# A change to a kernel

A Trainium2 kernel in raw Bass. Each change is traced through the code before it is run; then its result is given, and at the end why.

## The inputs

From the reference program:

~~~python
D_MODEL = 2048
BATCH = 1
SEQ = 256
DEPTH = 1
BRANCH_WIDTH = 1024
N_BRANCH = 3
GLA_HEADS = 4
GLA_DK = 128
GLA_DV = 256
GLA_RANK = 16
GLA_TAU = 16.0
GLA_CHUNK = 64
SWA_Q_HEADS = 16
SWA_KV_HEADS = 2
SWA_HEAD_DIM = 64
SWA_WINDOW = 128
MOBA_HEADS = 8
MOBA_HEAD_DIM = 128
MOBA_BLOCK = 256
MOBA_TOPK = 3
MOBA_Q_CHUNK = 16
DEEPNORM_ALPHA = (2 * DEPTH) ** 0.25
DEEPNORM_BETA = (8 * DEPTH) ** -0.25
LN_EPS = 1e-5
RMS_EPS = 1e-6
IN_SPLITS = (
    GLA_HEADS * GLA_DK, GLA_HEADS * GLA_DK, GLA_HEADS * GLA_DV, GLA_RANK, BRANCH_WIDTH,
    SWA_Q_HEADS * SWA_HEAD_DIM, SWA_KV_HEADS * SWA_HEAD_DIM, SWA_KV_HEADS * SWA_HEAD_DIM, BRANCH_WIDTH,
    MOBA_HEADS * MOBA_HEAD_DIM, MOBA_HEADS * MOBA_HEAD_DIM, MOBA_HEADS * MOBA_HEAD_DIM, BRANCH_WIDTH,
    N_BRANCH * D_MODEL,
)
VALUE_SEGMENTS = (2, 7, 11)
D_IN = sum(IN_SPLITS)
_first_inputs = first_inputs
_narrow_inputs = first_inputs
MIX_WIDTH = D_MODEL
CONV_CH = MIX_WIDTH // 2
CONV_GROUPS = 8
CHUNK = 64
def setup_inputs(seed=0):
    out = dict(first_inputs(seed))
    for name, value in second_inputs(seed + 1).items():
        if name != "x":
            out[name + "_2"] = value
    for name, value in third_inputs(seed + 2).items():
        if name != "x":
            out[name + "_3"] = value
    return out
def setup_inputs(seed=0):
    import zlib
    import numpy as np
    out = dict(_drawn_inputs(seed))
    spreads = {}
    factors = {'swa_sinks': 3.647, 'b_i_3': 6.288}
    for name, (base, spread) in spreads.items():
        noise = np.random.default_rng([zlib.crc32(name.encode()), seed]).standard_normal(out[name].shape)
        drawn = base * np.exp(spread * noise) if base else spread * noise
        out[name] = __import__('jax').numpy.asarray(drawn.astype(out[name].dtype))
    for name, factor in factors.items():
        out[name] = (out[name] * factor).astype(out[name].dtype)
    return out
~~~

## The kernel

This version passes the check below. Parts that the changes do not touch are left out, as marked.

~~~python
import math
from contextlib import ExitStack, contextmanager
import concourse.bass as bass
from concourse import mybir
import numpy as np
F32 = mybir.dt.float32
F32R = mybir.dt.float32r
I32 = mybir.dt.int32
ALU = mybir.AluOpType
ACT = mybir.ActivationFunctionType
AX = mybir.AxisListType.X
ds = bass.ds
P = 128
S = 256
D = 2048
KT = D // P
# ... lines 17 to 24 left out
G_H, G_RANK, G_TAU = 4, 16, 16.0
# ... lines 26 to 54 left out
R_DWW, R_DWB, R_CLG, R_CLB = 0, 31, 32, 33
R_SCW = 34
R_GLAB = R_SCW + SHORT_W * 3
R_MNG, R_CNG, R_GLAG = R_GLAB + 1, R_GLAB + 2, R_GLAB + 3
R_CM = R_GLAG + 1
T_GDNW = 2
R_ALL = 64
# ... lines 62 to 69 left out
MIXED = (0, 1, 2, 6, 7, 3, 4, 5)
MIXED2 = (4, 5, 0, 1, 2, 3, 6, 7)
# ... lines 72 to 77 stand in the diff
    LEFT = (116, 120, 122, 124, 126, 128, 130, 132, 134, 136, 138, 141)
    VALUES = (121, 123, 137, 139)
# ... lines 80 to 90 left out
class Count:
    def __init__(self):
        self.n, self.i, self.per = {}, None, {}
    def now(self, sem, k=0):
# ... lines 95 to 97 left out
    def next(self, sem, k=1):
        self.now(sem, k)
        return self.now(sem)
# ... lines 101 to 162 left out
def build(nc, I, out):
    plan, widths, landed = plan_weights()
    ctx = ExitStack()
    with ctx:
        free = [-(-nc.sbuf_base // 32) * 32]
        def sb(name, shape, dt=F32, at=None):
            if at is None:
                at = free[0]
                free[0] += -(-4 * int(np.prod(shape[1:])) // 32) * 32
            return nc.alloc_sbuf_tensor_at(name, shape, dt, offset=at)
        def sem(name):
            return ctx.enter_context(nc.semaphore(name))
# ... lines 175 to 178 left out
        x_both = sb("x_both", [P, KT, 2, S], F32R)
        x_hi, x_lo = x_both[:, :, 0], x_both[:, :, 1]
        xT = sb("xT", [P, 2 * KT, S], at=xT_at)
        xtok_at = free[0]
        xtok = sb("xtok", [P, 2, D])
        xtok_r = sb("xtok_r", [P, 2, D], F32R, xtok_at)
        ln_at = free[0]
        ln_gb = sb("ln_gb", [P, 2, D])
        ln_r = sb("ln_r", [P, 2 * D], F32R, ln_at)
        ARENA = 20480
        arena_at = free[0]
        arena = sb("arena", [P, ARENA])
        arena_r = sb("arena_r", [P, ARENA], F32R, arena_at)
        def rounded(name, at, *shape):
            return sb(name, [P, *shape], F32R, arena_at + 4 * at)
        y1_hi, y1_lo = rounded("y1_hi", 10240, 24, S), rounded("y1_lo", 0, 24, S)
        m_hi, m_lo = rounded("m_hi", 16384, KT, S), rounded("m_lo", 6144, KT, S)
        y_hi, y_lo = rounded("y_hi", 4096, KT, S), rounded("y_lo", 0, KT, S)
# ... lines 197 to 204 stand in the diff
        ndist = sb("ndist", [P, 384])
        levels = sb("levels", [P, 7, P])
        colp = sb("colp", [P, 8, R_ALL])
        small_at = free[0]
        small = sb("small", [P, 512])
        small_r = sb("small_r", [P, 512], F32R, small_at)
# ... lines 211 to 215 left out
        ps = ctx.enter_context(nc.psum_tensor("ps", [P, 8, 512], F32))
        def area(at, *shape, of=arena):
            n = int(np.prod(shape))
            assert at + n <= ARENA, (at, shape)
            v = of[:, at:at + n]
            if len(shape) == 2:
                v = v.rearrange("p (a b) -> p a b", b=shape[1])
            elif len(shape) == 3:
                v = v.rearrange("p (a b c) -> p a b c", b=shape[1], c=shape[2])
            return v
        def cols(at, n):
            return small[:, at:at + n]
        eps_ln, eps_rms, one, eps_diff = cols(0, 1), cols(1, 1), cols(2, 1), cols(3, 1)
# ... lines 229 to 259 left out
        gla_mm, gla_used, gla_vec, gla_act, gla_fac, gla_y = (sem(k) for k in (
# ... lines 261 to 277 left out
        sq_ready, ss_ready, root_ready = sem("sq_ready"), sem("ss_ready"), sem("root_ready")
        lam_landed, hid_ready = sem("lam_landed"), sem("hid_ready")
        ba_landed, ba_hi_ready, ba_ready, ba_mm, ba_out = (sem(k) for k in (
# ... lines 281 to 288 stand in the diff
            "tt_ready", "t_turned", "t_ready", "vT_ready", "vb_ready"))
        vn_mm, vn_ready, vb_cut, o_low, o_high, os_act = (sem(k) for k in (
            "vn_mm", "vn_ready", "vb_cut", "o_low", "o_high", "os_act"))
        y2_done, y2_hi = sem("y2_done"), sem("y2_hi")
# ... lines 293 to 299 stand in the diff
        y1 = area(0, 24, S)
# ... lines 301 to 307 left out
        a_sq, a_rn = area(13312, 8, S), area(15360, 4, S)
        a_at = ln_gb[:, 0, 0:4 * 384].rearrange("p (h n) -> p h n", h=4)
        s_q, s_kd, s_v = area(17408, 8, S), area(19456, 2, S), area(20224, 2, P)
        s_kT, s_vT = area(2560, S), area(2816, S, of=arena_r)
# ... lines 312 to 314 left out
        gated_r = area(17408, 2, 2, TW, of=arena_r)
        AT1 = 1536
        y2 = area(0, KT, S)
# ... lines 318 to 327 left out
        c_rows_r = [conv_rows(arena_r, 0), conv_rows(ln_r, 1)]
        ba_w = area(4096, KT, 16)
# ... lines 330 to 335 stand in the diff
        c_v_r = area(8192 + 16 * S, 8, S, of=arena_r)
        d_tt, d_tt_r, d_t = area(8192, 16, P), area(8192, 16, P, of=arena_r), area(10240, 16, P)
        d_vn, d_vb = area(12288, 2, 1024), area(2048, 2, 1024)
        d_l, d_at = area(14336, 8, 384), area(17408, 8, 384)
        d_osq, c_sq = area(8192, 8, S), area(14336, 8, S)
# ... lines 341 to 347 left out
        t_ln = tiny[:, 184:216].rearrange("p (f w t c) -> p f w t c", f=2, w=2, t=2)
# ... lines 349 to 351 left out
        t_gq, t_gw = tiny[:, 216:232].rearrange("p (t c) -> p t c", t=2), tiny[:, 232:233]
# ... lines 353 to 432 left out
        half = lambda v, u: v[64 * u:64 * u + 64]
# ... lines 434 to 446 left out
        def _(sp):
# ... lines 448 to 458 left out
            def rows(c):
                return slice(c * CH * P, (c + 1) * CH * P)
# ... lines 461 to 468 left out
            def parameters(c):
# ... lines 470 to 473 left out
                for dst, src in params[5 * (c - RING):5 * (c - RING) + 5]:
                    sp.dma_start(dst, src).then_inc(par_landed, 16)
# ... lines 476 to 544 left out
        def _(pool):
# ... lines 546 to 552 left out
        def _(pe):
# ... lines 554 to 634 left out
            def project(name, kind, src=stationary(x_hi, x_lo), width=TW, side=None, unroll=False, halves=False, norm=0,
                        late=lambda t: None):
                sec = plan[name]
                for t, u, it in tiles_of(pe, sec, unroll or norm > 0 or side is not None):
                    pe.wait_ge(tile_free[u], sec.tiles[u] + it)
                    tile(kind, u, sec.chunk(u, 0), sec.more(it), sec.chunks, src, width, side=side, halves=halves,
                         normed_next=norm if t == sec.n - 1 else 0, late=late(t))
            def keep_clock(u, times):
                for i in range(times):
                    pe.matmul(ps[:, 2 * u, 0:S], ident, upper[:, 0:S], start=True, stop=True)
# ... lines 645 to 648 left out
            def turn_hidden(it):
                u = 1 - plan["gu"].u0
                pe.wait_ge(staged, turn_count("gu", 0) + it)
                for e in range(4):
                    for h in range(2):
                        o = ps[:, 2 * u + e // 2, (e % 2) * S + h * P:(e % 2) * S + (h + 1) * P]
                        last = pe.transpose(o.bitcast(F32R), p_rows_r[:, h, e * P:(e + 1) * P], ident_r[:])
# ... lines 656 to 661 stand in the diff
                sec, base = plan[name], n.now(xTp_used)
# ... lines 663 to 676 left out
            def in_parts(parts):
                n.now(y_part, 4)
                def src(c, s):
# ... lines 680 to 683 left out
            def turned_tile(name, t):
                rows = list(by_token(name, t))[1]
# ... lines 686 to 737 left out
            def attention_steps(seq):
# ... lines 739 to 744 left out
                for s in range(4 * len(seq) + (8 if late else 6)):
# ... lines 746 to 760 left out
                    if s % 4 == 1 and 0 <= g < len(seq):
# ... lines 762 to 766 left out
                        for u in range(A.outs):
                            pe.wait_ge(probs_ready, at[probs_ready] + outs(g) + u + 1)
                            for c in range(3):
                                last = pe.transpose(ps[:, 6 + u, c * P:(c + 1) * P].bitcast(F32R),
                                                    A.p_r[:, u, c * P:(c + 1) * P], ident_r[:])
# ... lines 772 to 788 left out
                        last.then_inc(o_ready, 1)
# ... lines 790 to 796 stand in the diff
                if A.kind == "mlstm":
# ... lines 798 to 812 left out
            def third_mixers():
# ... lines 814 to 834 left out
                pe.matmul(ps[:, 7, 6:12], upper[:, 0:P], t_lf[:, 1], start=False, stop=True).then_inc(forget_mm, 1)
# ... lines 836 to 896 left out
            def first_mixers():
# ... lines 898 to 901 left out
                last.then_inc(gla_mm, 1)
                for _ in range(10):
                    yield
                for lv in range(8):
                    pe.wait_ge(gla_fac, lv + 1)
                    b = 4 + 2 * (lv % 2)
                    if lv >= 2:
                        pe.wait_ge(gla_used, lv - 1)
# ... lines 910 to 918 left out
                    last.then_inc(gla_mm, 1)
                    for _ in range(3 if lv < 7 else 2):
                        yield
                pe.wait_ge(gla_fac, 9)
                pe.wait_ge(gla_used, 7)
# ... lines 924 to 928 left out
                last.then_inc(gla_mm, 1)
                yield
                yield
                pe.wait_ge(gla_used, 9)
                for g in range(2):
# ... lines 934 to 939 left out
                    last.then_inc(gla_mm, 1)
# ... lines 941 to 944 left out
                for t in range(2):
                    last = pe.transpose(ps[:, 2 * plan["bkv"].u0, t * P:(t + 1) * P].bitcast(F32R),
                                        s_vT[:, t * P:(t + 1) * P], ident_r[:])
                last.then_inc(kv_turned, 1)
# ... lines 949 to 961 stand in the diff
                    yield
            def second_mixers():
# ... lines 964 to 971 stand in the diff
                        if at == Slots.head(h) + 2:
# ... lines 973 to 989 left out
            def narrow_step(at):
# ... lines 991 to 1003 left out
                if at == Slots.CUM + 1:
                    pe.wait_ge(g_ready, 1)
# ... lines 1006 to 1021 stand in the diff
                    pe.wait_ge(dt_ready, h)
# ... lines 1023 to 1028 left out
            def head_products(h):
                pe.wait_ge(silu2_done, 3 + h // 4)
# ... lines 1031 to 1051 left out
            def turn_values(i):
                f, t = i // 2, i % 2
                b = Slots.banks((1, 2, 9, 10)[i])[2][0]
                pe.wait_ge(silu2_done, 5 + f)
# ... lines 1056 to 1061 left out
            def level_left(j):
                f, lv = Slots.LEVELS[j]
                to = Slots.banks(j)[0][0]
                if j == 0:
                    pe.wait_ge(ln2_ready, 2)
# ... lines 1067 to 1112 left out
            def by_head(b, left, right):
# ... lines 1114 to 1116 left out
                last.then_inc(vn_mm, 1)
            def output_step(at):
# ... lines 1119 to 1129 left out
                if at == 3:
# ... lines 1131 to 1136 left out
                        last = pe.matmul(o[:, P:S], d_vn[:, 1, h * P:(h + 1) * P], d_at[:, h, S:384], start=False, stop=True)
                    last.then_inc(vn_mm, 1)
# ... lines 1139 to 1150 stand in the diff
                    pe.matmul(ps[:, 7, 0:S], ones[:], src, start=True, stop=True).then_inc(norm_mm, 1)
                if at == 2:
                    pe.wait_ge(vb_cut, 1)
# ... lines 1154 to 1240 left out
        def _(act):
            n = Count()
            def link(ins):
                ins.then_inc(act_order, 1)
                act.wait_ge(act_order, n.next(act_order))
# ... lines 1246 to 1281 left out
            def stage(name, t, u):
# ... lines 1283 to 1285 left out
                act.activation(list(by_token(name, t))[0], ps[:, 2 * u:2 * u + 2, :], ACT.Copy).then_inc(staged, 1)
# ... lines 1287 to 1300 left out
            def prime_hidden(name):
                for c in range(AHEAD):
                    s = (plan[name].first + c) % RING
                    act.activation(h_hi[:, s], hid[:, c * CH:(c + 1) * CH, :], ACT.Copy).then_inc(h_primed_hi, 1)
            def take_x(groups):
                for g in groups:
                    act.wait_ge(xTp_ready, n.next(xTp_ready))
# ... lines 1308 to 1321 left out
            def exp_steps(seq):
# ... lines 1323 to 1327 left out
                for s in range(4 * len(seq) + (8 if late else 6)):
                    g, u = (s - 2) // 4, (s - 2) % 4
                    if u < 2 and 0 <= g < len(seq):
# ... lines 1331 to 1335 left out
                        for t, (c0, c1) in enumerate(((0, P), (P, 384))):
# ... lines 1337 to 1341 left out
                            sums = {} if A.kind == "mlstm" else {"accum_out": rsum[e][:, k:k + 1]}
                            last = act.activation(A.p[:, u, c0:c1], A.sm[:, u, c0:c1], ACT.Exp,
                                                  bias=nmax[e][:, k:k + 1], **sums)
                        last.then_inc(exp_done, 1)
                    g = (s - 8) // 4
                    if s % 4 == 0 and 0 <= g < len(seq):
# ... lines 1348 to 1350 left out
                        for u in range(A.outs):
                            act.wait_ge(probsT_ready, at[probsT_ready] + outs(g) + u + 1)
                            act.activation(A.pT[:, u], ps[:, 6 + u, 0:384], ACT.Copy).then_inc(probsT_out, 1)
                    yield
            def third_mixers():
# ... lines 1356 to 1361 left out
                act.activation(t_ef, t_ef, ACT.Ln, bias=one).then_inc(log_ready, 1)
                act.wait_ge(lam_sum, 1)
                act.activation(lam[:, 2:4], lam[:, 0:2], ACT.Exp).then_inc(lam_exp, 1)
# ... lines 1365 to 1385 left out
                for at, _ in enumerate(exp_steps(dif.seq())):
                    if at == 20:
                        act.wait_ge(cut_ready, 1)
                        act.activation(c3_sq[:, 0:3], c3_cut[:, 0:3], ACT.Square, scale=SHRINK).then_inc(sq3_ready, 1)
# ... lines 1390 to 1392 left out
                act.activation(c3_sq[:, 3:4], c3_cut[:, 3:4], ACT.Square, scale=SHRINK).then_inc(sq3_ready, 1)
# ... lines 1394 to 1419 left out
            def hi_part3(ready, a, b):
                if ready is not None:
                    act.wait_ge(y3_ready, ready)
                act.activation(y_hi[:, a:b], y3[:, a:b], ACT.Copy).then_inc(y3_hi, 1)
            def first_mixers():
                for _ in range(3):
                    yield
                act.wait_ge(gla_vec, 1)
                link(act.activation(a_e[:, 0], a_e[:, 0], ACT.Exp))
                act.activation(a_e[:, 0], a_e[:, 0], ACT.Ln, bias=one).then_inc(gla_act, 1)
                for _ in range(6):
                    yield
                for lv in range(8):
                    act.wait_ge(gla_vec, lv + 2)
                    act.activation(a_e[:, lv % 2], a_e[:, lv % 2], ACT.Exp).then_inc(gla_act, 1)
                    for _ in range(3):
                        yield
                for _ in range(5):
                    yield
                act.wait_ge(gla_y, 1)
                act.activation(a_sq[:, 0:4], y1[:, 0:4, :], ACT.Square)
# ... lines 1441 to 1447 stand in the diff
                for p in range(5):
                    hi_part(p)
                    for _ in range((1, 5, 8, 8, 0)[p]):
# ... lines 1451 to 1453 left out
            def hi_part(p):
                if p == 0:
# ... lines 1456 to 1467 stand in the diff
            for g in range(AHEAD):
# ... lines 1469 to 1471 left out
            def at_start(t):
                taken = opening(None)
                def before(c):
                    if t == 0:
                        taken(c)
                    elif c == 6:
                        act.wait_ge(par_landed, 16 * len(params))
                        act.activation(alr_hi, alr_w, ACT.Copy).then_inc(alr_hi_ready, 1)
# ... lines 1480 to 1532 left out
            def cross_half(u):
                act.activation(f_sg[:, u], ps[:, 4 * u:4 * u + 4, S:2 * S], ACT.Copy).then_inc(cross_out, 1)
            def hidden_out(it):
                u = 1 - plan["gu"].u0
                act.wait_ge(turned, turn_count("gu", 0) + it)
                act.activation(hid[:, ds(4 * it, 4) if not isinstance(it, int) else slice(4 * it, 4 * it + 4), :],
                               ps[:, 2 * u:2 * u + 2, :].rearrange("p a (b s) -> p (a b) s", b=2), ACT.Copy).then_inc(tile_free[u], 1)
# ... lines 1540 to 1553 left out
            def ba_rounded():
                act.wait_ge(ba_landed, 16)
                act.activation(ba_hi, ba_w, ACT.Copy).then_inc(ba_hi_ready, 1)
            def conv_inputs(f, side=None):
                sec = plan[f"cvg{f}"]
                for t, u, it in tiles_of(act, sec, True):
# ... lines 1560 to 1563 left out
                    if t == 0:
                        act.activation(c_h[f][:, :, HP:HP + S], v, ACT.Copy).then_inc(tile_free[u], 1)
                    else:
                        act.activation(c_acc[:, 4 * f:4 * f + 4], v, ACT.Sigmoid).then_inc(conv_rows_ready, 1)
            def turned_conv(f):
                u = plan[f"cvg{f}"].taken(1)[0]
                def before(c):
                    if c == 3:
                        act.wait_ge(turned, turn_count(f"cvg{f}", 1))
                        act.activation(c_h[f][:, :, HP:HP + S], ps[:, 2 * u:2 * u + 2, :].rearrange("p a (c s) -> p (a c) s", c=2),
                                       ACT.Copy).then_inc(tile_free[u], 1)
                return before
            def second_mixers():
                for at in range(1000):
                    if at == Slots.GATES + 2:
                        act.wait_ge(gate_pre, 1)
                        act.activation(t_A, gdnA, ACT.Exp)
                        link(act.activation(t_e, t_e, ACT.Exp))
                        act.activation(t_e, t_e, ACT.Ln, bias=one).then_inc(gate_act, 1)
                    if at == Slots.CUM + 2:
                        act.wait_ge(g_ready, 1)
                        act.activation(t_beta, t_lb, ACT.Exp).then_inc(gate_act, 1)
# ... lines 1586 to 1595 stand in the diff
                            unit(f)
                    if at == Slots.TURN[0]:
# ... lines 1598 to 1605 left out
                    for h in range(GD_H):
                        if at == Slots.head(h) + 2:
                            act.wait_ge(dt_ready, h + 1)
                            act.activation(d_dt[:, h % 2], d_dt[:, h % 2], ACT.Exp).then_inc(dt_exp, 1)
# ... lines 1610 to 1612 left out
            def short_silu(t):
                act.wait_ge(conv2_done, t + 1)
                v = c_qkv[:, 4 * t:4 * t + 4]
                act.activation(v, v, ACT.Silu).then_inc(silu2_done, 1)
                if t < 4:
                    act.wait_ge(silu2_done, t + 1)
                    if t >= 2:
                        act.wait_ge(sums2_ready, t - 1)
                    act.activation(d_sq2[:, t % 2], v, ACT.Square).then_inc(sq2_ready, 1)
            def level_middle(j):
# ... lines 1623 to 1625 left out
                act.activation(d_xs[r].rearrange("p a b -> p (a b)"), ps[r, bank, :], ACT.Copy).then_inc(xs_ready, 1)
            def unit(f):
                act.wait_ge(kk_ready, 4 * f + 4)
                act.activation(d_tt[:, 8 * f:8 * f + 8], ident.unsqueeze(1).to_broadcast([P, 8, P]), ACT.Copy).then_inc(unit_ready, 1)
            def copy_turned(f, lv, banks):
                for e, b in enumerate(banks):
                    act.wait_ge(t_turned, Slots.turns(f, lv) - 1 + e)
                    act.activation(d_t[:, 8 * f + 4 * e:8 * f + 4 * e + 4].rearrange("p a b -> p (a b)"), ps[:, b, :],
                                   ACT.Copy).then_inc(t_ready, 1)
            def output_step(at):
                flat = lambda b: ps[:, b:b + 2, :].rearrange("p a s -> p (a s)")
                if at in (1, 3):
                    act.wait_ge(vn_mm, at)
                    act.activation(d_vn[:, at // 2], flat(4), ACT.Copy).then_inc(vn_ready, 1)
                if at == 4:
                    act.wait_ge(vn_mm, 4)
                    act.activation(y2[:, 12:16].rearrange("p a s -> p (a s)"), flat(6), ACT.Copy).then_inc(o_high, 1)
                if at == 5:
                    act.wait_ge(o_high, 1)
# ... lines 1645 to 1659 stand in the diff
            def high_part(a, b, count):
                act.wait_ge(y2_done, count)
                act.activation(y_hi[:, a:b], y2[:, a:b], ACT.Copy).then_inc(y2_hi, 1)
            def conv_norm_step(at):
                if at == 3:
                    act.wait_ge(norm_vec, 2)
                    act.activation(c_sq, c_acc, ACT.Square).then_inc(norm_act, 1)
                if at == 6:
                    act.wait_ge(norm_mm, 2)
                    act.activation(c_sq[:, 0], ps[:, 7, 0:S], ACT.Ln, bias=eps_ln, scale=1.0 / 1024).then_inc(norm_act, 1)
# ... lines 1670 to 1677 stand in the diff
                                              scale=colp[:, t, R_CLG:R_CLG + 1])
                    link(last)
                    act.activation(y_hi[:, 4 * f:4 * f + 4], y2[:, 4 * f:4 * f + 4], ACT.Copy).then_inc(y2_hi, 1)
# ... lines 1681 to 1684 left out
            for t, u, it in tiles_of(act, sec, True):
                splits(sec, u, it, before=None if t else turned_conv(1), side=side, halves=True)
                act.wait_ge(tile_done[u], sec.taken(t)[1])
                if t >= 2:
                    act.wait_ge(conv2_done, t - 1)
                act.activation(c_raw[:, u, :, RP:RP + S], ps[:, 2 * u:2 * u + 2, :].rearrange("p a (c s) -> p (a c) s", c=2),
                               ACT.Copy).then_inc(tile_free[u], 1)
            sec = plan["z"]
            for t, u, it in tiles_of(act, sec, True):
                splits(sec, u, it, side=side, halves=True)
                act.wait_ge(tile_done[u], sec.taken(t)[1])
                act.wait_ge(conv2_done, 6)
# ... lines 1697 to 1717 left out
            def third_rows():
                act.wait_ge(kif_landed, 32)
                act.activation(kif_hi[:], kif_w, ACT.Copy).then_inc(kif_hi_ready, 1)
# ... lines 1721 to 1740 left out
            for t, u, it in tiles_of(act, sec, opens=True, closes=True):
# ... lines 1742 to 1749 left out
                act.activation(v, v, ACT.Relu).then_inc(relu_done, 1)
                act.wait_ge(relu_done, t + 1)
# ... lines 1752 to 1762 left out
        def _(dve):
            n = Count()
            def link(ins):
                ins.then_inc(dve_order, 1)
                dve.wait_ge(dve_order, n.next(dve_order))
# ... lines 1768 to 1771 left out
            def stt(o, a, s, b, op0, op1, **kw):
                return dve.scalar_tensor_tensor(o, a, s, b, op0, op1, **kw)
            pi, pj, px, py = (v.bitcast(I32) for v in (posi, posj, posx, posy))
            dve.wait_ge(pool_made, 2)
            tt(ident_r[:], pi, pj, ALU.is_equal).then_inc(ident_ready, 1)
            def constants():
                dve.memset(eps_ln, LN_EPS)
                dve.memset(eps_rms, RMS_EPS)
# ... lines 1780 to 1783 left out
                for h in range(D_H):
# ... lines 1785 to 1791 stand in the diff
                yield
                for i, (dst, cmp) in enumerate([
# ... lines 1794 to 1796 left out
                    link(tt(dst, pi, pj, cmp))
                    dve.tensor_scalar(dst, dst, NEG, None, ALU.mult)
# ... lines 1799 to 1810 left out
            def take_table():
                dve.wait_ge(tableT_ready, 1)
                dve.tensor_copy(colp[:].rearrange("p t r -> p (t r)"), ps[:, 4, :]).then_inc(table_ready, 1)
# ... lines 1814 to 1858 left out
            def take_x(groups):
                for g in groups:
                    dve.wait_ge(xh_ready, n.next(xh_ready))
                    lo, hi = (v[:, 2 * g:2 * g + 2, :] for v in (x_lo, x_hi))
                    tt(lo, ps[:, 4 + g % 4, :].rearrange("p (a s) -> p a s", a=2), hi.bitcast(F32), ALU.subtract).then_inc(xTp_used, 1)
            def split_y(y, a, b):
                link(dve.tensor_copy(y_hi[:, a:b], y[:, a:b]))
                tt(y_lo[:, a:b], y[:, a:b], y_hi[:, a:b].bitcast(F32), ALU.subtract).then_inc(y_part, 1)
                dve.wait_ge(y_part, n.next(y_part))
# ... lines 1868 to 1900 left out
            def attention_steps(seq, scale, mask, y):
# ... lines 1902 to 1915 left out
                def lowered(g, u):
# ... lines 1917 to 1923 left out
                    else:
# ... lines 1925 to 1936 left out
                        stt(sm, ps[:, 4 + u, 0:384], scale(A), added, ALU.mult, ALU.add).then_inc(logits_used, 1)
# ... lines 1938 to 1947 left out
                def weights(g, u):
# ... lines 1949 to 1951 left out
                    if A.kind == "diff":
# ... lines 1953 to 1958 left out
                        stt(p0[:, P:384], p1[:, P:384], r[:, 3:4], p0[:, P:384], ALU.mult, ALU.add).then_inc(probs_ready, 1)
# ... lines 1960 to 2045 left out
            def third_mixers():
# ... lines 2047 to 2126 left out
                dve.reciprocal(t_root[:, 0:12], t_root[:, 0:12]).then_inc(scale_ready, 1)
# ... lines 2128 to 2191 left out
            def first_mixers():
                yield
                dve.wait_ge(gla_mm, 1)
# ... lines 2195 to 2197 left out
                dve.wait_ge(dve_order, n.next(dve_order, G_H))
                yield
                stt(a_e[:, 0], a_b, -1.0, a_b, ALU.mult, ALU.min).then_inc(gla_vec, 1)
# ... lines 2201 to 2215 left out
                def sides(v, lv):
                    half = 1 << lv
                    v = v.rearrange("p h (c w) -> p (h c) w", w=2 * half)
                    return v[:, :, 0:half], v[:, :, half:2 * half]
                def level_factors(lv):
                    half = 1 << lv
# ... lines 2222 to 2226 left out
                def weigh_level(lv):
# ... lines 2228 to 2231 left out
                    dve.sem_inc(gla_fac, 1)
                def merge_level(lv):
                    dve.wait_ge(gla_mm, lv + 2)
                    b = 4 + 2 * (lv % 2)
                    if lv == 7:
                        dve.tensor_copy(a_at[:, :, P:S], ps[:, b, :].rearrange("p (h s) -> p h s", h=4)).then_inc(gla_used, 1)
# ... lines 2238 to 2245 left out
                    last.then_inc(gla_used, 1)
# ... lines 2247 to 2260 left out
                dve.sem_inc(gla_fac, 1)
# ... lines 2262 to 2265 left out
                for g in range(2):
                    dve.wait_ge(gla_mm, 11 + g)
# ... lines 2268 to 2276 left out
                dve.tensor_copy(s_v[:].rearrange("p a s -> p (a s)"), ps[:, 2 * u, 0:S]).then_inc(tile_free[u], 1)
# ... lines 2278 to 2293 stand in the diff
                                           lambda A: y1[:, 8:16] if A.kind == "swa" else y1[:, 16:24])
                yield
                for p in range(5):
                    lo_part(p)
                    for _ in range((1, 5, 8, 8, 0)[p]):
# ... lines 2299 to 2403 left out
            def whole(u, count):
                dve.wait_ge(cross_out, count)
# ... lines 2406 to 2478 left out
            def narrow_step(at):
# ... lines 2480 to 2487 left out
                if at == Slots.GATES:
# ... lines 2489 to 2491 left out
                    stt(t_e, t_ba, -1.0, t_ba, ALU.mult, ALU.min).then_inc(gate_pre, 1)
                if at == Slots.CUM:
# ... lines 2494 to 2496 left out
                    stt(t_g, t_x, -1.0, t_A.unsqueeze(1).to_broadcast([P, 2, 8]), ALU.mult, ALU.mult).then_inc(g_ready, 1)
# ... lines 2498 to 2502 left out
            def short_step(t, k):
# ... lines 2504 to 2511 left out
                else:
                    last.then_inc(conv2_done, 1)
            def head_gates(f):
                dve.wait_ge(ln2_ready, f + 1)
# ... lines 2516 to 2521 left out
                stt(t_gl[:, :, r], t_ln[:, f, 1], -0.5, t_lb[:, :, r], ALU.mult, ALU.add).then_inc(keys_ready, 1)
                dve.wait_ge(keys_ready, f + 1)
# ... lines 2524 to 2560 left out
                tt(d_vb[:, t, TW * f:TW * f + TW].rearrange("p (h c) -> p h c", h=4), ps[:, b, :].rearrange("p (h c) -> p h c", h=4),
                   t_beta[:, t, 4 * f:4 * f + 4].unsqueeze(2).to_broadcast([P, 4, P]), ALU.mult).then_inc(vb_ready, 1)
# ... lines 2563 to 2569 stand in the diff
                    tt(d_vb[:, 1], d_vb[:, 1], flat(6), ALU.add).then_inc(vb_cut, 1)
                if at == 4:
                    dve.wait_ge(vn_mm, 4)
                    dve.tensor_copy(rows(8, 12), flat(4)).then_inc(o_low, 1)
# ... lines 2574 to 2586 stand in the diff
                if at == 23:
                    low_part(12, 16, 4)
                    dve.wait_ge(y_part, 4)
                    over()
            def gated_z(t):
                u, count = plan["z"].taken(t)
                dve.wait_ge(turned, turn_count("z", t))
                v = y2[:, 8 + 4 * t:12 + 4 * t].rearrange("p (a b) s -> p a (b s)", a=2)
                link(tt(v, v, ps[:, 2 * u:2 * u + 2, :], ALU.mult))
                dve.sem_inc(tile_free[u], 1)
            def low_part(a, b, count):
                dve.wait_ge(y2_hi, count)
                tt(y_lo[:, a:b], y2[:, a:b], y_hi[:, a:b].bitcast(F32), ALU.subtract).then_inc(y_part, 1)
# ... lines 2600 to 2603 left out
            def conv_norm_step(at):
                if at == 3:
                    dve.wait_ge(norm_mm, 1)
# ... lines 2607 to 2619 stand in the diff
                for t, u, it in tiles_of(dve, sec, True):
                    splits(sec, u, it, before=opening(t, "cvg0") if f == 0 else None, side=side, halves=True)
                    if f == 0 and t == 0:
                        for k in range(SHORT_W):
                            last = dve.tensor_copy(scw[:, k, :].rearrange("p (a t) -> p a t", a=3),
                                                   colp[:, :, R_SCW + 3 * k:R_SCW + 3 * k + 3].rearrange("p t a -> p a t"))
# ... lines 2626 to 2710 left out
~~~

## The check

Each version is built for the chip and then run in the instruction-level simulator with its race detector on. The run must end, and the outputs must be finite and agree with the reference within bounds. A version can fail by a data race, a semaphore race, a deadlock, NaN or inf, wrong values, a read of memory that it has not written, or a refusal by the build. The simulator fills memory that was never written with NaN and refuses most reads of bytes that still belong to an earlier tile.

## Change 1, to the kernel above

~~~diff
--- before.py
+++ after.py
@@ -72,6 +72,7 @@
 class Slots:
     BA, BA_OUT, GATES, CUM = 2, 10, 12, 16
     SHORT, BUILD, OUT, CONV = 48, (92, 108), 144, 144
+    SUMS = (58, 74, 89, 105)
     FIRST = (102, 118)
     TURN = (105, 119)
     LEVELS = ((0, 1), (0, 2), (1, 1), (0, 3), (1, 2), (0, 4), (1, 3), (0, 5), (1, 4), (0, 6), (1, 5), (1, 6))
@@ -197,8 +198,9 @@
         h_hi, h_lo = rounded("h_hi", 16384, RING, CH, S), rounded("h_lo", 18432, RING, CH, S)
         ident_r = sb("ident_r", [P, P], F32R)
         ident = ident_r[:].bitcast(F32)
-        ones = sb("ones", [P, P])
+        share = sb("share", [P, P])
         upper = sb("upper", [P, S])
+        ones = upper[:, P:S]
         causal = sb("causal", [P, 384])
         band = sb("band", [P, 384])
         causalT = sb("causalT", [P, 384])
@@ -281,8 +283,8 @@
             "ba_landed", "ba_hi_ready", "ba_ready", "ba_mm", "ba_out", ))
         gate_pre, gate_act, g_ready = (sem(k) for k in (
             "gate_pre", "gate_act", "g_ready", ))
-        conv2_done, silu2_done, sq2_ready, sums2_ready, ln2_ready, keys_ready = (sem(k) for k in (
-            "conv2_done", "silu2_done", "sq2_ready", "sums2_ready", "ln2_ready", "keys_ready"))
+        conv2_done, silu2_done, sq2_ready, sums2_ready, sums2_rows, rows2_turned, ln2_ready, keys_ready = (sem(k) for k in (
+            "conv2_done", "silu2_done", "sq2_ready", "sums2_ready", "sums2_rows", "rows2_turned", "ln2_ready", "keys_ready"))
         x2_ready, dt_ready, dt_exp, kk_ready, built = (sem(k) for k in (
             "x2_ready", "dt_ready", "dt_exp", "kk_ready", "built"))
         tt_ready, t_turned, t_ready, vT_ready, vb_ready = (sem(k) for k in (
@@ -293,7 +295,7 @@
         norm_vec, norm_mm, norm_act, crs_done = (
             sem(k) for k in ("norm_vec", "norm_mm", "norm_act", "crs_done"))
         staged, turned, conv_rows_ready = sem("staged"), sem("turned"), sem("conv_rows_ready")
-        cross_out, gate_silu, up_whole, relu_done = (sem(k) for k in ("cross_out", "gate_silu", "up_whole", "relu_done"))
+        cross_out, relu_done = (sem(k) for k in ("cross_out", "relu_done"))
         wide_order = sem("wide_order")
         unit_ready, xp_ready, xs_ready, yp_ready, inv_ready = (sem(k) for k in (
             "unit_ready", "xp_ready", "xs_ready", "yp_ready", "inv_ready"))
@@ -330,6 +332,7 @@
         ba_both, nar_ba = rounded("ba_both", 4352, KT, 32), area(4864, S)
         ba_hi, ba_lo = ba_both[:, :, 0:16], ba_both[:, :, 16:32]
         d_sq2 = area(4096, 2, 4, S)
+        d_sums, d_sums_r = area(16384, 4, S), area(16384, 4, S, of=arena_r)
         d_xs = area(5120, 8, P // 2)
         d_dt = area(6144, 2, 2, 384)
         c_qkv = area(8192, 24, S)
@@ -656,6 +659,10 @@
                 last.then_inc(turned, 1)
             def turn_out(t):
                 turn("om", t, lambda h, e: e_gate_r[:, t, h, e * P:(e + 1) * P], 3)
+            def sum_rows(o, j, src, start=True, stop=True):
+                return pe.matmul(o[32 * j:32 * j + 32], ones[:, 0:32], src, start=start, stop=stop)
+            def spread_rows(o, j, src):
+                return pe.matmul(o, share[32 * j:32 * j + 32], src[32 * j:32 * j + 32], start=True, stop=True)
             def spread(o, column):
                 return pe.transpose(o.bitcast(F32R), column.to_broadcast([P, P]), ident_r[:])
             def project_opening(name, normed=True, side=None, kind="F", late=lambda t: None, behind_pair=None):
@@ -790,7 +797,7 @@
                     yield
             def inputs_of(A):
                 if A.kind == "swa":
-                    pe.wait_ge(root_ready, n.next(root_ready, 2))
+                    pe.wait_ge(gla_used, 10)
                     pe.wait_ge(tile_free[plan["bkv"].u0], plan["bkv"].taken(0)[1])
                 if A.kind == "moba":
                     taken("cqk")
@@ -949,13 +956,17 @@
                 yield
                 yield
                 pe.wait_ge(sq_ready, n.next(sq_ready))
-                for g in range(2):
-                    for e in range(2):
-                        v = a_sq[:, 4 * g:4 * g + 4, :].rearrange("p (h e) s -> p h e s", e=2)
-                        last = pe.matmul(ps[:, 4 + g, :].rearrange("p (h s) -> p h s", h=2), ones[:], v[:, :, e, :],
-                                         start=(e == 0), stop=(e == 1))
-                    last.then_inc(ss_ready, 1)
-                for _ in range(8):
+                for e in range(2):
+                    for h in range(G_H):
+                        last = sum_rows(ps[:, 4, 0:S], h, a_sq[:, 2 * h + e], start=(e == 0), stop=(e == 1))
+                last.then_inc(ss_ready, 1)
+                for _ in range(3):
+                    yield
+                pe.wait_ge(gla_fac, 10)
+                for h in range(G_H):
+                    last = spread_rows(ps[:, 4 + h, 0:S], h, a_rn[:, 0])
+                last.then_inc(gla_mm, 1)
+                for _ in range(5):
                     yield
                 yield from attention_steps(first_pairs)
                 while True:
@@ -964,8 +975,11 @@
                 for at in range(1000):
                     narrow_step(at)
                     for t in range(4):
-                        if at in (Slots.SHORT + 16 * t + 9, Slots.SHORT + 16 * t + 10):
-                            head_sums(t, at - Slots.SHORT - 16 * t - 9)
+                        if at == Slots.SUMS[t]:
+                            head_sums(t)
+                    for f in range(2):
+                        if at == Slots.SUMS[2 + f] + 1:
+                            turn_sums(f)
                     for h in range(GD_H):
                         if at == Slots.head(h):
                             spread_gates(h)
@@ -1006,16 +1020,23 @@
                     pe.matmul(ps[:, 6, 0:8], upper[:, 0:P], t_g[:, 0], start=True, stop=True)
                     pe.matmul(ps[:, 6, 8:16], ones[:], t_g[:, 0], start=True, stop=False)
                     pe.matmul(ps[:, 6, 8:16], upper[:, 0:P], t_g[:, 1], start=False, stop=True).then_inc(ba_mm, 1)
-            def head_sums(t, c):
-                if c == 0:
-                    pe.wait_ge(sq2_ready, t + 1)
-                    if t == 3:
-                        pe.wait_ge(ln2_ready, 1)
+            def head_sums(t):
+                pe.wait_ge(sq2_ready, t + 1)
+                if t >= 2:
+                    pe.wait_ge(sums2_rows, t - 1)
+                if t == 3:
+                    pe.wait_ge(ln2_ready, 1)
                 for h in range(4):
-                    i = (t % 2) * 16 + (t // 2) * 8 + c * 4 + h
-                    last = pe.matmul(ps[:, 7, i:i + 1], d_sq2[:, t % 2, h, c * P:(c + 1) * P], ones[:, 0:1], start=True, stop=True)
-                if c == 1:
-                    last.then_inc(sums2_ready, 1)
+                    last = pe.matmul(ps[32 * h:32 * h + 32, 7, (t % 2) * S:(t % 2) * S + S], ones[:, 0:32], d_sq2[:, t % 2, h],
+                                     start=True, stop=True)
+                last.then_inc(sums2_ready, 1)
+            def turn_sums(f):
+                pe.wait_ge(sums2_rows, 3 + f)
+                for w in range(2):
+                    for c in range(2):
+                        at = (2 * w + c) * P
+                        last = pe.transpose(ps[:, 7, at:at + P].bitcast(F32R), d_sums_r[:, 2 * w + f, c * P:(c + 1) * P], ident_r[:])
+                last.then_inc(rows2_turned, 1)
             def spread_gates(h):
                 pe.wait_ge(keys_ready, h // 4 + 1)
                 if h:
@@ -1139,12 +1160,15 @@
                 if at == 6:
                     pe.wait_ge(os_act, 1)
                     for half in range(2):
-                        for j in range(2):
-                            i = 2 * half + j
-                            if i == 3:
-                                pe.wait_ge(norm_act, 2)
-                            last = pe.matmul(ps[:, 4 + i, :], ones[:], d_osq[:, 2 * i:2 * i + 2].rearrange("p a s -> p (a s)"),
-                                             start=True, stop=True)
+                        for j in range(4):
+                            last = sum_rows(ps[:, 4, half * S:(half + 1) * S], j, d_osq[:, 4 * half + j])
+                    last.then_inc(vn_mm, 1)
+                if at == 10:
+                    pe.wait_ge(os_act, 3)
+                    pe.wait_ge(norm_act, 2)
+                    for half in range(2):
+                        for j in range(4):
+                            last = spread_rows(ps[:, 4 + j, half * S:(half + 1) * S], j, d_osq[:, half])
                         last.then_inc(vn_mm, 1)
             def conv_norm_step(at):
                 def channel_sums(src):
@@ -1441,7 +1465,8 @@
                 yield
                 act.activation(a_sq[:, 4:8], y1[:, 4:8, :], ACT.Square).then_inc(sq_ready, 1)
                 yield
-                roots(a_rn, G_H, 1.0 / S, eps_rms)
+                act.wait_ge(ss_ready, 1)
+                act.activation(a_rn[:, 0], ps[:, 4, 0:S], ACT.Sqrt, bias=eps_rms, scale=1.0 / S).then_inc(root_ready, 1)
                 for _ in range(7):
                     yield
                 yield from exp_steps(first_pairs)
@@ -1456,12 +1481,6 @@
                     act.wait_ge(o_used, len(first_pairs))
                 act.wait_ge(y_gated, p + 1)
                 act.activation(y1_hi[:, 4 * p:4 * p + 4, :], y1[:, 4 * p:4 * p + 4, :], ACT.Copy).then_inc(y_hi_ready, 1)
-            def roots(dst, heads, scale, eps):
-                for g in range(heads // 2):
-                    act.wait_ge(ss_ready, n.next(ss_ready))
-                    last = act.activation(dst[:, 2 * g:2 * g + 2, :].rearrange("p a s -> p (a s)"), ps[:, 4 + g % 4, :],
-                                          ACT.Sqrt, bias=eps, scale=scale)
-                    last.then_inc(root_ready, 1)
             def ln_root(e):
                 act.wait_ge(var_ready, n.next(var_ready))
                 act.activation(stat[:, 28 + e:29 + e], stat[:, 3 + 2 * e:4 + 2 * e], ACT.Sqrt, bias=eps_ln).then_inc(std_ready, 1)
@@ -1586,10 +1605,15 @@
                     for t in range(6):
                         if at == Slots.SHORT + 16 * t + 7:
                             short_silu(t)
+                    for t in range(4):
+                        if at == Slots.SUMS[t] + 1:
+                            act.wait_ge(sums2_ready, t + 1)
+                            act.activation(d_sums[:, t], ps[:, 7, (t % 2) * S:(t % 2) * S + S], ACT.Copy).then_inc(sums2_rows, 1)
                     for f in range(2):
                         if at == (91, 107)[f]:
-                            act.wait_ge(sums2_ready, 3 + f)
-                            act.activation(t_ln[:, f].rearrange("p w t c -> p (w t c)"), ps[:, 7, 16 * f:16 * f + 16], ACT.Ln,
+                            act.wait_ge(rows2_turned, 1 + f)
+                            sums = ps[:, 7].rearrange("p (b h r) -> p b h r", b=4, r=32)[:, :, :, 0]
+                            act.activation(t_ln[:, f].rearrange("p w t c -> p (w t) c"), sums, ACT.Ln,
                                            bias=eps_rms).then_inc(ln2_ready, 1)
                     for f in range(2):
                         if at == Slots.FIRST[f] - 1:
@@ -1645,15 +1669,12 @@
                     act.wait_ge(o_low, 1)
                     act.activation(d_osq, y2[:, 8:16], ACT.Square).then_inc(os_act, 1)
                 if at == 7:
-                    for half in range(2):
-                        act.wait_ge(vn_mm, 5 + half)
-                        r = d_osq[:, 4 * half:4 * half + 4].rearrange("p a s -> p (a s)")
-                        act.activation(r, flat(4 + 2 * half), ACT.Ln, bias=eps_rms, scale=1.0 / (P * P)).then_inc(os_act, 1)
-                    for half in range(2):
-                        act.wait_ge(os_act, 2 + half)
-                        r = d_osq[:, 4 * half:4 * half + 4]
-                        act.activation(r, r, ACT.Exp, scale=-0.5).then_inc(os_act, 1)
-                if at == 9:
+                    act.wait_ge(vn_mm, 5)
+                    r = d_osq[:, 0:2].rearrange("p a s -> p (a s)")
+                    act.activation(r, ps[:, 4, :], ACT.Ln, bias=eps_rms, scale=1.0 / (P * P)).then_inc(os_act, 1)
+                    act.wait_ge(os_act, 2)
+                    act.activation(r, r, ACT.Exp, scale=-0.5).then_inc(os_act, 1)
+                if at == 12:
                     high_part(8, 12, 1)
                 if at == 22:
                     high_part(12, 16, 2)
@@ -1670,8 +1691,8 @@
                 if at == 7:
                     act.wait_ge(norm_act, 2)
                     act.activation(c_sq[:, 0], c_sq[:, 0], ACT.Exp, scale=-0.5).then_inc(norm_act, 1)
-                if at in (10, 12):
-                    f = at // 2 - 5
+                if at in (15, 18):
+                    f = at // 3 - 5
                     act.wait_ge(crs_done, f + 1)
                     for t in range(4 * f, 4 * f + 4):
                         last = act.activation(y2[:, t], c_acc[:, t], ACT.Silu, bias=colp[:, t, R_CLB:R_CLB + 1],
@@ -1785,7 +1806,7 @@
                     dve.memset(slopes_c[:, h:h + 1], 2.0 ** (-8.0 * (h + 1) / D_H))
                 yield
                 dve.memset(ones[:], 1.0)
-                dve.memset(upper[:, P:S], 1.0)
+                dve.memset(share[:], 1.0 / 32)
                 for m in (causal, causalT):
                     dve.memset(m[:, P:S], 0.0)
                 link(tt(upper[:, 0:P], pi, pj, ALU.is_ge))
@@ -2278,16 +2299,16 @@
                 yield
                 yield
                 yield
-                dve.wait_ge(root_ready, n.next(root_ready, 2))
-                for h in range(G_H):
-                    last = dve.reciprocal(a_rn[:, h], a_rn[:, h])
-                    if h < G_H - 1:
-                        yield
-                link(last)
-                yield
+                dve.wait_ge(root_ready, 1)
+                dve.reciprocal(a_rn[:, 0], a_rn[:, 0]).then_inc(gla_fac, 1)
+                for _ in range(4):
+                    yield
+                dve.wait_ge(gla_mm, 13)
                 for e in range(2):
                     ya = y1[:, 0:8].rearrange("p (h e) s -> p h e s", e=2)[:, :, e, :]
-                    stt(ya, ya, colp[:, e, R_GLAG:R_GLAG + 1], a_rn, ALU.mult, ALU.mult)
+                    last = stt(ya, ya, colp[:, e, R_GLAG:R_GLAG + 1], ps[:, 4:8, 0:S], ALU.mult, ALU.mult)
+                    if e == 1:
+                        last.then_inc(gla_used, 1)
                     yield
                 yield from attention_steps(first_pairs, lambda A: 64.0 ** -0.5 if A.kind == "swa" else float(P) ** -0.5,
                                            lambda A: band[:] if A.kind == "swa" else causal[:],
@@ -2563,7 +2584,6 @@
             def output_step(at):
                 flat = lambda b: ps[:, b:b + 2, :].rearrange("p a s -> p (a s)")
                 rows = lambda a, b: y2[:, a:b].rearrange("p a s -> p (a s)")
-                root = lambda a: d_osq[:, a:a + 4].rearrange("p a s -> p (a s)")
                 if at == 2:
                     dve.wait_ge(vn_mm, 2)
                     dve.wait_ge(vb_ready, 4)
@@ -2574,13 +2594,13 @@
                 if at == 6:
                     dve.wait_ge(os_act, 1)
                     gated_z(0)
-                if at == 8:
-                    dve.wait_ge(os_act, 4)
-                    stt(rows(8, 12), rows(8, 12), t_gw, root(0), ALU.mult, ALU.mult).then_inc(y2_done, 1)
-                if at == 9:
+                if at == 11:
+                    dve.wait_ge(vn_mm, 6)
+                    stt(y2[:, 8:12], y2[:, 8:12], t_gw, ps[:, 4:8, 0:S], ALU.mult, ALU.mult).then_inc(y2_done, 1)
+                if at == 13:
                     low_part(8, 12, 1)
-                    dve.wait_ge(os_act, 5)
-                    link(stt(rows(12, 16), rows(12, 16), t_gw, root(4), ALU.mult, ALU.mult))
+                    dve.wait_ge(vn_mm, 7)
+                    link(stt(y2[:, 12:16], y2[:, 12:16], t_gw, ps[:, 4:8, S:2 * S], ALU.mult, ALU.mult))
                 if at == 20:
                     gated_z(1)
                     dve.sem_inc(y2_done, 1)
@@ -2607,13 +2627,13 @@
                     stt(c_acc, ps[:, 7:8, 0:S].to_broadcast([P, 8, S]), -1.0 / 1024, c_acc, ALU.mult, ALU.add).then_inc(norm_vec, 1)
                     dve.wait_ge(norm_act, 1)
                     channel_sum(c_sq, c_sq)
-                if at == 9:
+                if at == 14:
                     dve.wait_ge(norm_act, 3)
                     for f in range(2):
                         v = c_acc[:, 4 * f:4 * f + 4]
                         tt(v, v, c_sq[:, 0:1].to_broadcast([P, 4, S]), ALU.mult).then_inc(crs_done, 1)
-                if at in (11, 13):
-                    f = at // 2 - 5
+                if at in (17, 21):
+                    f = at // 4 - 4
                     low_part(4 * f, 4 * f + 4, f + 2)
             def conv_inputs(f, side=None):
                 sec = plan[f"cvg{f}"]
~~~

### Trace

1. Hunks in order.
- `Slots.SUMS = (58, 74, 89, 105)` is added.
- `share` takes the allocation of `ones`; `ones` becomes `upper[:, P:S]`.
- New semaphores `sums2_rows` and `rows2_turned`; `gate_silu` and `up_whole` are removed.
- `d_sums` and `d_sums_r` are placed at arena 16384, 4×256 elements.
- PE `sum_rows` and `spread_rows` are 32-partition matmuls.
- PE `inputs_of` for swa waits `gla_used` 10 instead of `root_ready`.
- PE GLA sums go into bank 4 by quadrant, then spread into banks 4..7.
- PE `head_sums` and `turn_sums` use bank 7.
- PE `output_step` at 6 and 10 uses banks 4..7.
- ACT does one Sqrt into `a_rn[:, 0]`; `roots` is removed.
- ACT copies bank 7 to `d_sums`; Ln reads a strided view of bank 7.
- ACT `output_step` and `conv_norm_step` change slots and counts.
- DVE memsets `share`, takes one reciprocal, and its stt reads `ps[:, 4:8]`; output and conv slots move.

2. Space and constants. `share` replaces `ones` at equal size. DVE writes `ones[:]` with 1.0, the same bytes the dropped `upper[:, P:S]` memset wrote, and `share` with 1/32. Two semaphores come and two go. No printed line uses the removed names.

3. GLA accumulation in bank 4. For e=0, heads 0..3 each use `start=True` on partitions 32h..32h+31, columns 0:256. For e=1 they accumulate. Does one start clear another head's bits? The Trainium skill, "PSUM — Partial Sum Buffer", gives the zero region as bank × written quadrants and calls groups in different quadrants independent. Each head owns one quadrant, so the sums hold. `a_sq[:, 2h+e]` matches the old "(h e)" view.

4. GLA counts.
- `ss_ready` now reaches 1; ACT waits 1.
- `root_ready` reaches 1; DVE waits 1.
- `gla_fac` has 8 level increments plus one `sem_inc`, which is 9; the reciprocal makes 10, and PE waits 10.
- `gla_mm` has 1 + 8 + 1 + 2 = 12, agreeing with `11 + g`; the spread makes 13, and DVE waits 13.
- `gla_used` is waited at 9 in the old code; the e=1 stt makes 10 if nothing else increments it in the omitted lines 2268 to 2276.
The spread overwrites bank 4 only after Sqrt, `root_ready`, reciprocal and `gla_fac` 10, so that read is finished.

5. Spread matmuls. `share[32j:32j+32]` and `src[32j:32j+32]` start on the same partition, K=32, M=128; 32 equal rows times 1/32 return the value. These are different row tiles, and in GLA each writes its own bank 4+h. In `output_step` at 10, half 0 writes banks 4,5,6,7 with j=0..3, then half 1 writes bank 4 again with j=0. A bank is always written by the same row tile, so the row-tile collision does not arise.

6. `head_sums` by trip.
- t=0, slot 58: columns 0:256 of bank 7; ACT copies at slot 59 after `sums2_ready` 1.
- t=1, slot 74: columns 256:512, waiting only on `sq2_ready` 2. Can it meet ACT's copy of t=0? That copy is at ACT slot 59, and the Square raising `sq2_ready` to 2 is at slot 71 on the same engine. The same skill page calls the ScalarE queue strict FIFO, and the increment rides on a later engine instruction, so the copy precedes it in queue order, with no semaphore of its own on this path.
- t=2, slot 89: waits `sums2_rows` 1, covering the reader of columns 0:256.
- t=3, slot 105: waits `sums2_rows` 2 and `ln2_ready` 1.
`turn_sums(0)` at 90 waits `sums2_rows` 3, so copies 0..2 are done before the whole bank is overwritten. `turn_sums(1)` at 106 waits 4, and Ln for f=0 is covered by `ln2_ready` 1. ACT order is short_silu(2) at 87, copy at 90, Ln at 91: every wait is satisfiable. The Ln view takes column r=0 of each 32 group, index (w, c, h), which matches `d_sums_r[:, 2w+f]` with t=f and t=2+f.

7. `d_sums` writer and reader names. ACT writes `d_sums`, an F32 view of `arena`; PE transposes `d_sums_r`, the F32R alias of the same bytes. Is a read under the alias legal without a rounding write? The kernel declares both names for `d_tt` and `d_tt_r`, and ACT `unit` writes `d_tt`, but the lines that read `d_tt_r` are left out. The Trainium skill does not say. This stays an open risk.

8. Location of `d_sums`. Arena 16384..17408 is `h_hi[:, 0:2]` if CH is 2 (ring 16384..18432 bounded by `h_lo`), and it lies inside `d_l` (14336..17408), covering heads at offsets 2048..3072, which are heads 5 (part), 6 and 7. `d_l` for heads 4..7 follows `keys_ready` 2, which follows `ln2_ready` 2, which follows `turn_sums(1)`; the last read of `d_sums` therefore precedes those writes, provided the omitted build lines gate that way. `c_sq` ends at 16384 and does not overlap. Use of `h_hi` in this phase is not printed.

9. `output_step` at 6. PE waits `os_act` 1, after `o_high` and `o_low`, so bank 4 readers are done. Both halves use `start=True, stop=True`; clearing bits loses no data. `vn_mm` reaches 5; ACT Ln reads bank 4 into `d_osq[:, 0:2]`, after PE finished reading `d_osq`. `os_act` goes 2, 3. Slot 10 waits `os_act` 3 and `norm_act` 2 (bank 7 read by ACT at 6). DVE's bank 7 read at slot 3 precedes through `norm_mm` 2's chain.

10. `output_step` at 10 against DVE at 11. `last.then_inc(vn_mm, 1)` sits inside the `half` loop: 6 after half 0, 7 after half 1. DVE at 11 runs `dve.wait_ge(vn_mm, 6)` and reads `ps[:, 4:8, 0:S]` on all 128 partitions. PE goes straight on to half 1, writing `ps[:, 4 + j, S:2S]` on all 128 partitions, with no wait between the halves. Does any line hold DVE past half 1? Its earlier waits are `os_act` 1, `turned` in `gated_z(0)` and the slot-3 `norm_` waits; none printed implies `vn_mm` 7. The PSUM page states that a TensorE write and a VectorE read on one bank × quadrant collide even on disjoint columns. So the half-1 writes and the stt read share banks 4..7 with nothing ordering them.

11. Remaining slots. DVE 13 waits `y2_hi` 1 (ACT 12, after `y2_done` 1) and `vn_mm` 7. Conv: DVE 14 raises `crs_done`; ACT 15 and 18 give f=0,1 and `y2_hi` 2, 3; DVE 17 and 21 give f=0,1 and wait 2, 3; ACT 22 gives 4 after `y2_done` 2 at DVE 20; DVE 23 waits 4. No cycle appears. The release of banks 4..7 to later projections after DVE 13 is in omitted lines.

12. Weighing. Counts and values close, and no deadlock shows. The F32R alias of step 7 is only possible. The bank conflict of step 10 is unordered on every schedule, and step 6's t=1 write rests on queue order alone. The forecast is a data race on PSUM banks 4..7, provided the detector works by bank rather than by byte; by byte, the columns are disjoint and the version would pass.

Verdict before the run: it fails with a data race (chance of passing: 42 in 100).

### Result

The version failed with a data race.

~~~text
PsumBankConflict: PSUM bank conflict (core 0): DVE READ(ps) and the earlier PE WRITE(ps) both use PSUM bank 4, partitions 0-31, and nothing orders them: the earlier instruction is PE instruction #6800 and engine DVE is only synchronized with PE instructions through #6799.
Prior Instruction I-10106 :  PE Matmult out=[dt.float32@ps_set+2304:[[4096, 128], [1, 256]]] in=[dt.float32@arena_58_set+8448:[[20480, 32], [1, 256]], dt.float32@share_69_set:[[128, 32], [1, 128]]] start_tensor_calc=True stop_tensor_calc=True tile_size=(32, 128) tile_position=(0, 0) 
Current Instruction I-23991 : DVE TensorScalarPtr wait:S[vn_mm]>=6 out=[dt.float32@arena_58_set+2048:[[20480, 128], [1, 1024]]] in=[dt.float32@arena_58_set+2048:[[20480, 128], [1, 1024]], dt.float32@ln_gb_56_set+3560:[[4096, 128], [1, 1]], dt.float32@ps_set+2048:[[4096, 128], [512, 4], [1, 256]]] op0=AluOpType.mult reverse0=False op1=AluOpType.mult reverse1=False apply_transpose=False is_tensor_scalar_addr=False is_scalar_tensor_tensor=True is_tensor_tensor_scan=False negate_second_output=False  update:S[y2_done]++1
~~~

## Trying a fix

Step 10 found it: PE Matmult I-10106, instruction #6800, is half 1's first write to bank 4. DVE I-23991 waits only for `vn_mm` 6, covering PE through #6799. Its `stt` must follow half 1 too, so it must wait for 7.

~~~diff
--- before.py
+++ after.py
@@ -2596,5 +2596,5 @@
                     gated_z(0)
                 if at == 11:
-                    dve.wait_ge(vn_mm, 6)
+                    dve.wait_ge(vn_mm, 7)
                     stt(y2[:, 8:12], y2[:, 8:12], t_gw, ps[:, 4:8, 0:S], ALU.mult, ALU.mult).then_inc(y2_done, 1)
                 if at == 13:
~~~

At `vn_mm` 7 both halves have landed in banks 4 to 7, so neither DVE read overlaps their writes. PE needs nothing from DVE between the halves, so the longer wait adds no cycle. The totals stay at 7 for `vn_mm` and 2 for `y2_done`. The remaining risk is a later PE use of these banks, or a wrong value hidden by the stop; the left-out lines likely gate the reuse through `y_part`. Passing is favoured. Chance of passing: 83 in 100.

The patched version passed the check.

The run confirms that `vn_mm` 7 at DVE slot 11 orders the first-half read after both halves; the patched version was not run on a chip. This cures the fault, and gives up the overlap of that read with half 1, which the shared banks forbid. The wait for 7 at slot 13 now repeats slot 11's. The try's "must follow half 1" is too strict: half 1 could be made to wait for the read instead (`y2_done` 1), which was not tried. The forecast guessed at left-out lines for the later reuse of the banks.

## Why change 1 failed

The deciding rule is in the Trainium skill, "PSUM — Partial Sum Buffer": two engines on one bank × quadrant at the same time collide even on disjoint columns. Before the change, half 0 used banks 4 and 5 and half 1 banks 6 and 7, so a signal per half was safe; DVE read `root(0)` from SBUF. On a chip (not run) an overlap would, by that page, raise `PSUM_COLLISION` and mostly give the reader wrong data.

The trace in hindsight. Step 10 decided it, though its list of DVE's earlier waits is incomplete: it omits `vn_mm` 2 with `vb_ready` 4 at slot 2 and `vn_mm` 4 at slot 4, none of which implies `vn_mm` 7.

The failure settles step 12's proviso: between two engines in PSUM the detector works by bank × quadrant, not by byte. The patched version keeps the `d_sums`/`d_sums_r` alias of step 7, the placement of step 8 and the t=1 write of step 6, so the check accepts them; chip behaviour is not run. For that write, `sq2_ready` 2 rides on a later ScalarE instruction (slot 48 + 16 + 7 = 71). Step 6 judges the t=2 write by columns only: by bank it must also be ordered against ACT's copy of t=1 (slot 75), which `sums2_rows` 1 does not cover but `sq2_ready` 3 (slot 87) does in the same way. Steps 4 (`gla_used`, `gla_mm`), 7, 8 (CH guessed as 2), 9 (`norm_mm` chain) and 11 (bank release) rested partly on left-out lines.

To carry over. When a change signals PSUM results in parts, check that the parts lie in different banks or quadrants. If later matmuls write other columns of the same bank × quadrant, order them against the read: the reader's wait covers the last of them, or they wait for the reader.
